# A change to a kernel

A Trainium2 kernel in raw Bass. Each change is traced through the code before it is run; then its result is given, and at the end why.

## The inputs

From the reference program:

~~~python
D_MODEL = 1024
BATCH = 1
SEQ = 512
DEPTH = 2
N_MIXERS = 2
N_POOL_LAYERS = (DEPTH + 1) // 2
N_MLA_LAYERS = DEPTH // 2
POOL_WINDOWS = (2, 4, 8, 16)
N_POOL_GROUPS = len(POOL_WINDOWS)
POOL_GROUP = D_MODEL // N_POOL_GROUPS
N_HEADS = D_MODEL // 128
QK_NOPE_DIM = 128
QK_ROPE_DIM = 64
V_HEAD_DIM = 128
Q_LORA_RANK = 3 * D_MODEL // 8
KV_LORA_RANK = D_MODEL // 8
QK_HEAD_DIM = QK_NOPE_DIM + QK_ROPE_DIM
ROPE_THETA = 10000.0
Q_BLOCK = 128
D_FF = ((8 * D_MODEL // 3 + 255) // 256) * 256
RMS_EPS = 1e-6
DEPTH_2 = 1
N_MIXERS_2 = 4
QBLOCK = 128
NORM_EPS = 1e-6
NEG_BIG = -1e30
F32 = jnp.float32
DA_HEADS = 8
DA_HEAD_DIM = 64
DA_IN_WIDTH = 3 * DA_HEADS * 2 * DA_HEAD_DIM
NSA_HEADS = 16
NSA_KV_GROUPS = 2
NSA_HEAD_DIM = 64
NSA_QBLOCK = 64
CMP_BLOCK = 32
CMP_STRIDE = 16
CMP_HIDDEN = 256
SEL_BLOCK = 64
N_SELECT = 8
WINDOW = 512
NSA_IN_WIDTH = NSA_HEADS * NSA_HEAD_DIM + 6 * NSA_KV_GROUPS * NSA_HEAD_DIM + 3 * NSA_HEADS
GDN_HEADS = 8
GDN_HEAD_DIM = 128
def setup_inputs(seed=0):
    out = dict(first_inputs(seed))
    for name, value in second_inputs(seed + 1).items():
        if name != "x":
            out[name + "_2"] = value
    return out
def setup_inputs(seed=0):
    import zlib
    import numpy as np
    out = dict(_drawn_inputs(seed))
    spreads = {}
    factors = {'mla_q_norm': 8.0,
     'mla_kv_norm': 6.359,
     'norm_ffn_2': 3.616,
     'da_q_norm_2': 3.797,
     'da_k_norm_2': 3.41,
     'da_subln_2': 3.66,
     'moe_b_group_2': 4.746,
     'moe_b_router_2': 7.007}
    for name, (base, spread) in spreads.items():
        noise = np.random.default_rng([zlib.crc32(name.encode()), seed]).standard_normal(out[name].shape)
        drawn = base * np.exp(spread * noise) if base else spread * noise
        out[name] = jnp.asarray(drawn.astype(out[name].dtype))
    for name, factor in factors.items():
        out[name] = (out[name] * factor).astype(out[name].dtype)
    return out
~~~

## The kernel

This version passes the check below. Parts that the changes do not touch are left out, as marked.

~~~python
from contextlib import ExitStack
from dataclasses import dataclass
import numpy as np
import concourse.bass as bass
from concourse import mybir
F32 = mybir.dt.float32
F32R = mybir.dt.float32r
I32 = mybir.dt.int32
U32 = mybir.dt.uint32
ALU = mybir.AluOpType
ACT = mybir.ActivationFunctionType
AX_X = mybir.AxisListType.X
P = 128
S = 512
T = S // P
D = 1024
C = D // P
# ... lines 18 to 20 left out
UNIT = 2048
SLOTS = 2
POOL_WINDOWS = (2, 4, 8, 16)
ORDER = (2, 3, 0, 1)
MLA_PARTS = ((0, 2), (2, 5), (5, 8))
H = 8
# ... lines 27 to 43 left out
FFN_UNITS = 3 * FC // 2
# ... lines 45 to 47 left out
U_DA = U_FFN1 + FFN_UNITS
U_DA_OUT = U_DA + 12
# ... lines 50 to 133 left out
def build_program(nc, stream, experts, x, positions, gains, rows, lams, router, consts, band, out, moe_rows):
    ctx = ExitStack()
    with ctx:
# ... lines 137 to 148 left out
        PS = ctx.enter_context(nc.psum_tensor("PS", [P, 8, 512], F32))
# ... lines 150 to 157 left out
        AH = sb("AH", [P, C, S], F32R)
        AL = sb("AL", [P, C, S], F32R)
        wctx = ctx.enter_context(ExitStack())
        raw = sb("raw", [P, SLOTS, UNIT], where=wctx)
        WH = sb("WH", [P, SLOTS, UNIT], F32R, where=wctx)
        WL = sb("WL", [P, SLOTS, UNIT], F32R, where=wctx)
# ... lines 164 to 166 left out
        def gain_col(name, c=0):
            a, _ = GAIN_COLS[name]
            return gain[:, a + c:a + c + 1]
# ... lines 170 to 174 left out
        unit_lo = lasting("unit_lo")
        unit_used = lasting("unit_used")
# ... lines 177 to 182 left out
        def split_hi(act, u, turn=0):
            act.wait_ge(unit_landed[u % SLOTS], 16 * (u // SLOTS + 1) + 16 * turn)
            if u >= SLOTS:
                act.wait_ge(unit_used, u - SLOTS + 1 + SLOTS * turn)
            act.activation(WH[:, u % SLOTS, :], raw[:, u % SLOTS, :], ACT.Copy).then_inc(unit_hi, 1)
        def split_lo(dve, u, turn=0):
            dve.wait_ge(unit_hi, u + 1 + SLOTS * turn)
            dve.tensor_tensor(WL[:, u % SLOTS, :], raw[:, u % SLOTS, :], WH[:, u % SLOTS, :].bitcast(F32),
                              ALU.subtract).then_inc(unit_lo, 1)
        def product(pe, acc, lhs_hi, lhs_lo, rhs_hi, rhs_lo, start, stop, resumed=False):
            pe.matmul(acc, lhs_lo, rhs_hi, start=start, stop=False, skip_group_check=resumed)
            pe.matmul(acc, lhs_hi, rhs_lo, start=False, stop=False, skip_group_check=resumed)
            return pe.matmul(acc, lhs_hi, rhs_hi, start=False, stop=stop, skip_group_check=resumed)
        def keep_busy(pe, bank, n, some=None):
# ... lines 197 to 238 left out
        def through_latent_attention(held):
# ... lines 240 to 257 left out
            down_made = sem("f0_tile_made")
            mix_row_here = sem("mla_mix_row_here")
# ... lines 260 to 264 left out
            emptied = [sem("mla_up_emptied_act"), sem("mla_up_emptied_dve")]
            with nc.Block() as block, ExitStack() as tmp:
# ... lines 267 to 273 left out
                with ExitStack() as late:
                    mix_row = sb("mla_mix_row", [P, D], where=late)
                    mix_rows_g = sb("mla_rows_g", [P, 2, D], where=late)
# ... lines 277 to 434 left out
                V = sb("V", [P, T, D], where=held)
# ... lines 436 to 503 left out
                part = sb(tag + "part", [P, 4, 256], F32, gone)
# ... lines 505 to 509 left out
        def swiglu(block, tag, u0, silu, memory, entered, meanwhile, leave):
# ... lines 511 to 554 left out
            def bank(odd, k):
                return PS[:, (0 if odd else 4) + k, 0:256]
            def output(odd, i, f_half, half):
                cols = slice(256 * half, 256 * half + 256)
# ... lines 559 to 851 left out
            def _(pool):
                def rejoin_tile(t):
                    cols = slice(t * P, t * P + P)
# ... lines 855 to 947 left out
        def mla_down(block, tmp, v, added_made, row_here, row, rows_g, mla_row, mla_row_here, angle, ang, rot, CTH, CTL,
                     krot, KN, ct_lo, kr_rotated):
            down_made = sem("mla_down_made")
            squared = sem("mla_squared")
# ... lines 952 to 1019 left out
            def _(act):
                def squares(n):
# ... lines 1022 to 1026 left out
                    act.activation(q_dn(t), q_part(t), ACT.Square, scale=Q_LORA ** -0.5,
                                   accum_out=sc[:, t, 0:1]).then_inc(squared, 1)
                    act.activation(kv_dn(t), kv_part(t), ACT.Square, scale=KV_LORA ** -0.5,
                                   accum_out=sc[:, t, 1:2]).then_inc(squared, 1)
                    act.wait_ge(squared, 2 * n + 2)
                    act.activation(sc[:, t, 2:4], sc[:, t, 0:2], ACT.Sqrt, bias=const("eps")).then_inc(rooted, 1)
                def ct_hi(n):
                    t = ORDER[n]
                    act.wait_ge(turned, n + 1)
                    act.activation(ct(CTH, t), ct_banks(t), ACT.Copy).then_inc(hi, 1)
# ... lines 1037 to 1126 left out
        def mla_up(block, tmp, CTH, CTL, ct_lo, last_turn, rot, krot, kr_rotated, QN, QR, KN, KR, V, emptied):
            made = sem("mla_up_made")
# ... lines 1129 to 1134 left out
            def wait_made(engine, n):
                if n in unit_ends:
                    engine.wait_ge(unit_used, unit_ends[n])
                else:
                    engine.wait_ge(made, n + 1 - sum(end < n for end in unit_ends))
            def bank(n):
                return PS[:, (n + 4) % 8, :]
# ... lines 1142 to 1154 left out
            def _(pe):
                for n in range(last + 1):
                    if n >= 8:
                        pe.wait_ge(emptied[n % 2], (n - 8) // 2 + 1)
                    acc = bank(n)
                    u = U_MLA + (3 if n < 4 else 4 if n < 8 else 5 if n < 12 else 6)
                    if n in (0, 4, 8, 12):
                        pe.wait_ge(unit_lo, u + 1)
# ... lines 1163 to 1177 left out
                    elif n < 24:
                        for t in range(T):
                            pe.wait_ge(rotated, 4 * (ORDER.index(t) + 1))
# ... lines 1181 to 1192 left out
                    mm.then_inc(unit_used if n in unit_ends else made, 1)
# ... lines 1194 to 1196 left out
            def _(act):
                for n in range(0, last + 1, 2):
                    wait_made(act, n)
                    dst, scale = home(n)
                    act.activation(dst, bank(n), ACT.Copy, scale=scale).then_inc(emptied[0], 1)
# ... lines 1202 to 1204 left out
            def _(dve):
                for n in range(1, last + 1, 2):
                    wait_made(dve, n)
                    dst, scale = home(n)
                    dve.tensor_scalar(dst, bank(n), scale, None, ALU.mult).then_inc(emptied[1], 1)
                    if n in (5, 9, 13):
                        split_lo(dve, U_MLA + 5 + (n - 5) // 4)
                    if n in (5, 7, 9, 11):
                        k = (n - 5) // 2
                        t = ORDER[k]
                        dve.wait_ge(emptied[0], k // 2 + 1)
                        dve.wait_ge(emptied[1], k // 2 + 1)
# ... lines 1217 to 1230 left out
        def mla_attend(block, QN, KN, QR, KR, V, O, up_emptied):
# ... lines 1232 to 1238 left out
            emptied = sem("m_emptied")
            N = H // 2 * T
            RING = 3
            with ExitStack() as tmp:
# ... lines 1243 to 1248 left out
                def _(pe):
                    def scores(i):
                        pair, q = divmod(i, T)
                        mine = slice(q * P, (q + 1) * P)
                        keys = slice(0, (q + 1) * P)
                        if i < 2:
                            pe.wait_ge(up_emptied[0], 15 + i)
                            pe.wait_ge(up_emptied[1], 15 + i)
                        else:
                            pe.wait_ge(maxed, 2 * (i - 1))
                        for m in range(2):
                            half = slice(64 * m, 64 * m + 64)
                            pe.matmul(PS[:, 2 * (i % 2) + m, keys], QR[half, pair, mine], KR[half, keys], start=True,
                                      stop=False)
                        for m in range(2):
                            h = 2 * pair + m
                            pe.matmul(PS[:, 2 * (i % 2) + m, keys], QN[:, h, mine], KN[:, h, keys], start=False,
                                      stop=True).then_inc(scored, 1)
# ... lines 1267 to 1277 left out
                    def weigh(j):
                        pair, q = divmod(j, T)
                        if j >= 2:
                            pe.wait_ge(emptied, j - 1)
# ... lines 1282 to 1298 left out
                def _(act):
                    for i in range(N + 2):
# ... lines 1301 to 1308 left out
                        if 0 <= j < N:
# ... lines 1310 to 1312 left out
                            for m in range(2):
                                act.wait_ge(turned, 2 * j + m + 1)
                                act.activation(turned_probs[:, j % 2, m, 0:w], PS[:, 4 + m, 0:w],
                                               ACT.Copy).then_inc(copied, 1)
# ... lines 1317 to 1319 left out
                def _(dve):
                    for i in range(N + 4):
# ... lines 1322 to 1335 left out
                        if 0 <= j < N:
# ... lines 1337 to 1339 left out
                            dve.tensor_tensor(O[:, q, 2 * pair * P:2 * (pair + 1) * P].rearrange("p (m d) -> p m d", m=2),
                                              PS[:, 6 + j % 2, 0:2 * P].rearrange("p (m d) -> p m d", m=2),
                                              factor[:, j, :].unsqueeze(2).broadcast_to([P, 2, P]),
                                              ALU.mult).then_inc(emptied, 1)
                        if i == 7:
                            split_lo(dve, U_MLA + 8)
        def second_swiglu_and_differential_attention(O, held):
# ... lines 1347 to 1350 left out
            made = sem("mo_made")
# ... lines 1352 to 1357 left out
            down_made = sem("f1_tile_made")
            mix_row_here = sem("da_mix_row_here")
            with nc.Block() as block, ExitStack() as later:
# ... lines 1361 to 1370 left out
                def _(pe):
# ... lines 1372 to 1376 left out
                    for d in range(2):
                        pe.wait_ge(unit_lo, u0 + d + 1)
# ... lines 1379 to 1384 left out
                def _(act):
                    for t in range(T):
                        act.wait_ge(turned, t + 1)
                        act.activation(AH[:, :, t * P:(t + 1) * P], tile_banks(t), ACT.Copy).then_inc(o_hi, 1)
# ... lines 1389 to 1391 left out
                def _(dve):
                    for t in range(T):
                        dve.wait_ge(o_hi, t + 1)
                        dve.tensor_tensor(AL[:, :, t * P:(t + 1) * P], tile_banks(t),
                                          AH[:, :, t * P:(t + 1) * P].bitcast(F32), ALU.subtract).then_inc(o_lo, 1)
# ... lines 1397 to 1399 left out
                with ExitStack() as tmp:
                    silu = sb("f1silu", [P, 2, S], F32, tmp)
                    with ExitStack() as late:
                        mix_row = sb("da_mix_row", [P, D], where=late)
                        mix_rows_g = sb("da_rows_g", [P, 2, D], where=late)
# ... lines 1405 to 1414 left out
                    def _(pe):
                        pe.wait_ge(unit_lo, u0 + 3)
                        unit_into(pe, 2, 0)
                        unit_into(pe, 2, 1)
                        pe.wait_ge(unit_lo, u0 + 4)
                        unit_into(pe, 3, 0).then_inc(made, 1)
                        unit_into(pe, 3, 1).then_inc(made, 1)
# ... lines 1422 to 1425 left out
                        unit_into(pe, 3, 2).then_inc(made, 1)
# ... lines 1427 to 1445 left out
                    def _(dve):
                        def add(t):
                            if t < T - 1:
                                dve.wait_ge(made, t + 1)
# ... lines 1450 to 1465 left out
                        split_lo(dve, U_FFN1 + 1)
# ... lines 1467 to 1469 left out
                    def load_row(sp):
                        sp.wait_ge(unit_used, U_DA - 4)
                        sp.dma_start(mix_row[:, :], rows[6:7, :].broadcast_to([P, D])).then_inc(mix_row_here, 16)
                    swiglu(block, "f1", U_FFN1, silu, memory, f,
                           {("gate", 0): lambda pe: turn_tile(pe, f, 2, 2, rows_g),
                            ("gate", 1): lambda pe: turn_tile(pe, f, 3, 3, rows_g)},
                           Leave(down_made, v, mix_rows_g, load_row, None))
                scored, weighed, made, heads_lo = differential_attention(block, later, w, v, down_made, mix_row_here, mix_row,
                                                                         mix_rows_g)
# ... lines 1479 to 1481 left out
                run_experts(block, m, *route(block, m, scored, weighed, made, heads_lo))
        def differential_attention(block, held, w, v, down_made, mix_row_here, mix_row, mix_rows_g):
            QT = sb("QT", [P, H, S], where=held)
            KT = sb("KT", [P, H, S], where=held)
            V = sb("da_V", [P, T, D], where=held)
            flat = sb("da_flat", [P, 2 * T * D], where=held)
            square = sb("da_square", [P, 2, 512], where=held)
            total = sb("da_total", [P, 2, H * T], where=held)
            stat = sb("da_head_stat", [P, 2, T, H], where=held)
            ls = sb("lam_s", [P, 8], where=held)
            unsloped = sb("da_unsloped", [P, H], where=held)
            QK = flat[:, :].rearrange("p (t n) -> p t n", t=T)
            O = flat[:, T * D:2 * T * D].rearrange("p (t d) -> p t d", t=T)
            half = flat[:, 0:T * D].rearrange("p (m n) -> p m n", m=2)
            lam_ready = sem("lam_ready")
            v_here = sem("da_emptied")
            qk_here = [sem("da_qk_emptied_act"), sem("da_qk_emptied_dve")]
            scores_read = sem("d_maxed")
            heads_out = sem("d_heads_out")
            squared = sem("d_heads_squared")
            def buffer(i, m):
                h, q = divmod(i, T)
                if q < T - 1:
                    at = 768 * (h % 2) + P * q * (q + 1) // 2
                    return half[:, m, at:at + (q + 1) * P]
# ... lines 1507 to 1515 stand in the diff
            made = sem("da_made")
            squared = sem("da_squared")
            summed = sem("da_summed")
# ... lines 1519 to 1526 left out
            half_lo = sem("da_half_lo")
            stat = sb("da_stat", [P, T, 32], where=held)
            root = sb("da_root", [P, T, 32], where=held)
            lam = sb("lam", [P, 4, 64], where=held)
# ... lines 1531 to 1537 stand in the diff
                    load_unit(sp, u)
                sp.wait_ge(w.gained, T)
                sp.wait_ge(unit_used, U_DA)
                sp.dma_start(lam[:, :, :].rearrange("p a n -> p (a n)"),
                             lams.broadcast_to([P, 256])).then_inc(lam_here, 16)
# ... lines 1543 to 1599 stand in the diff
                    act.wait_ge(turned, n + 1)
                    dst, scale = home(n)
                    act.activation(dst, PS[:, n % 4, :], ACT.Copy, scale=scale).then_inc(qk_emptied[0], 1)
                square_tile(act, w, 0, ORDER[0])
# ... lines 1604 to 1611 left out
                split_hi(act, U_DA)
# ... lines 1613 to 1615 left out
                split_hi(act, U_DA + 1)
# ... lines 1617 to 1624 left out
                for b in range(6):
                    if b == 0:
                        u = U_DA + 2
                        act.wait_ge(unit_landed[u % SLOTS], 16 * (u // SLOTS + 1))
                        act.wait_ge(unit_used, u - SLOTS + 1)
                        for half, done in ((slice(0, 1024), half_hi), (slice(1024, 2048), unit_hi)):
                            act.activation(WH[:, u % SLOTS, half], raw[:, u % SLOTS, half], ACT.Copy).then_inc(done, 1)
                    elif b < 5:
                        split_hi(act, U_DA + 2 * b + 2)
                    else:
                        act.activation(spare[:, 4:5], ident[:, 0:1], ACT.Exp).then_inc(exp_loaded, 1)
# ... lines 1636 to 1644 stand in the diff
                            act.wait_ge(made, 3 * b + k + 1)
                        else:
                            act.wait_ge(unit_used, U_DA + 2 * b + 2)
                        if b < 4:
                            if n >= 2:
                                act.wait_ge(summed, n - 1)
                            act.activation(square[:, n % 2, :], PS[:, bank(b, k), :], ACT.Square).then_inc(squared, 1)
# ... lines 1652 to 1663 stand in the diff
                        act.wait_ge(summed, 17)
                        act.activation(root[:, :, :], stat[:, :, :], ACT.Sqrt).then_inc(rooted, 1)
            @block.vector
            def _(dve):
                def normal_tile(t):
                    qk = QK[:, t, :].rearrange("p (g d) -> p g d", d=64)
                    dve.tensor_tensor(qk, qk, stat[:, t, :].unsqueeze(2).broadcast_to([P, 32, 64]),
                                      ALU.mult).then_inc(normal, 1)
                def add(n):
                    t = ORDER[n]
                    if n < T - 1:
                        dve.wait_ge(down_made, n + 1)
                    else:
                        dve.wait_ge(unit_used, U_DA)
# ... lines 1678 to 1688 left out
                dve.wait_ge(mix_row_here, 16)
                gain_tile(dve, v, 0, ORDER[0], rows_g, mix_row)
                finish(1)
                gain_tile(dve, v, 1, ORDER[1], rows_g, mix_row)
                tile_lo(dve, v, 0, ORDER[0])
                split_lo(dve, U_DA)
                add(2)
                tile_lo(dve, v, 1, ORDER[1])
                split_lo(dve, U_DA + 1)
                finish(2)
                add(3)
                gain_tile(dve, v, 2, ORDER[2], rows_g, mix_row)
                finish(3)
                tile_lo(dve, v, 2, ORDER[2])
                gain_tile(dve, v, 3, ORDER[3], rows_g, mix_row)
                tile_lo(dve, v, 3, ORDER[3])
                for b in range(5):
                    if b == 4:
# ... lines 1707 to 1709 left out
                        dve.wait_ge(emptied, 16)
                        normal_tile(0)
                        normal_tile(1)
                    if b == 0:
                        u = U_DA + 2
                        for half, ready, count, done in ((slice(0, 1024), half_hi, 1, half_lo),
                                                         (slice(1024, 2048), unit_hi, u + 1, unit_lo)):
                            dve.wait_ge(ready, count)
                            dve.tensor_tensor(WL[:, u % SLOTS, half], raw[:, u % SLOTS, half],
                                              WH[:, u % SLOTS, half].bitcast(F32), ALU.subtract).then_inc(done, 1)
                    else:
                        split_lo(dve, U_DA + 2 * b + 2)
                    if b < 4:
                        for k in range(T):
                            t = ORDER[k]
                            n = 4 * b + k
                            dve.wait_ge(squared, n + 1)
                            dve.tensor_reduce(stat[:, t, 8 * b:8 * b + 8],
                                              square[:, n % 2, :].rearrange("p (g d) -> p g d", d=64), AX_X,
# ... lines 1729 to 1736 left out
                    split_lo(dve, U_DA + 2 * b + 3)
                dve.wait_ge(lam_here, 16)
                for k in range(2):
                    dve.tensor_tensor_reduce(lam[:, 2 * k, :], lam[:, 2 * k, :], lam[:, 2 * k + 1, :], 1.0, 0.0,
                                             ALU.mult, ALU.add, ls[:, k:k + 1]).then_inc(lam_step, 1)
                dve.tensor_scalar(unsloped[:, :], const("unslope"), gain_col("da_q"), None,
                                  ALU.mult).then_inc(lam_ready, 1)
                dve.wait_ge(lam_exp, 1)
                dve.tensor_tensor(ls[:, 4:5], ls[:, 3:4], ls[:, 2:3], ALU.subtract).then_inc(lam_step, 1)
                dve.wait_ge(lam_step, 3)
                dve.tensor_scalar(ls[:, 5:6], ls[:, 4:5], -LAMBDA_INIT, None, ALU.add).then_inc(lam_ready, 1)
                dve.wait_ge(lam_ready, 1)
                for n in range(1, 16, 2):
# ... lines 1750 to 1759 stand in the diff
            combined = sem("d_combined")
            turned = sem("d_turned")
            copied = sem("d_copied")
            weighed = sem("d_weighed")
# ... lines 1764 to 1767 left out
            PARTS = (slice(0, H - 2), slice(H - 2, H))
            inverse = total[:, 1, :].rearrange("p (h q) -> p q h", q=T)
            first = total[:, 0, :].rearrange("p (h q) -> p q h", q=T)
            N = H * T
            turned_probs = sb("d_turned_probs", [P, 2, S], where=held)
            least = sb("d_least", [P, 2 * N], where=held)
            factor = sb("d_factor", [P, 2, N], where=held)
            head_junk = sb("d_head_junk", [P, T, P], where=held)
# ... lines 1776 to 1778 left out
            def _(pe):
                def scores(i):
                    h, q = divmod(i, T)
                    if i < 2:
                        pe.wait_ge(qk_here[0], 7 + i)
                        pe.wait_ge(qk_here[1], 7 + i)
                    else:
                        pe.wait_ge(maxed, 2 * (i - 1))
                    for m in range(2):
                        rows64 = slice(m * 64, m * 64 + 64)
                        pe.matmul(PS[:, 2 * (i % 2) + m, 0:(q + 1) * P], QT[rows64, h, q * P:(q + 1) * P],
                                  KT[rows64, h, 0:(q + 1) * P], start=True, stop=True).then_inc(scored, 1)
                def turn(j):
                    q = j % T
                    if j == 0:
                        pe.wait_ge(v_here, 24)
# ... lines 1795 to 1800 left out
                def weigh(j):
                    h, q = divmod(j, T)
                    pe.wait_ge(copied, j + 1)
                    if q == 0 and h >= 2:
                        pe.wait_ge(heads_out, h - 1)
                    for k in range(q + 1):
# ... lines 1807 to 1817 stand in the diff
            @block.scalar
            def _(act):
                def head_root(act, part):
                    act.wait_ge(stepped, 3 + 2 * part)
                    act.activation(stat[:, 1, :, PARTS[part]], stat[:, 0, :, PARTS[part]], ACT.Sqrt, bias=const("eps")
                                   ).then_inc(rooted, 1)
                def head_out(h):
                    act.wait_ge(weighed, T * (h + 1))
# ... lines 1826 to 1836 stand in the diff
                        act.wait_ge(turned, j + 1)
                        if j >= 2:
                            act.wait_ge(weighed, j - 1)
# ... lines 1840 to 1847 stand in the diff
                        head_root(act, 0)
                head_out(H - 1)
                head_root(act, 1)
            @block.vector
            def _(dve):
                def sum_squares(h):
                    dve.wait_ge(head_square, 3 * h + 3)
                    dve.tensor_reduce(stat[:, 0, :, h], head_junk[:, :, 0:32], AX_X, ALU.add).then_inc(squared, 1)
                dve.wait_ge(lam_ready, 2)
                for i in range(N + 6):
                    h, q = divmod(i, T)
                    if i < N:
# ... lines 1860 to 1862 left out
                        for m in range(2):
                            dve.wait_ge(scored, 2 * i + m + 1)
                            dve.tensor_tensor_reduce(buffer(i, m), PS[:, 2 * (i % 2) + m, 0:w],
                                                     const("alibi")[:, S - w:S], 2.0 ** (-8.0 * (h + 1) / H), -NEG * 1e8,
                                                     ALU.add, ALU.min, least[:, 2 * i + m:2 * i + m + 1]
                                                     ).then_inc(maxed, 1)
                    if q == 2 and 1 <= h <= H:
                        mine = slice(T * (h - 1), T * h)
# ... lines 1871 to 1873 left out
                        dve.scalar_tensor_tensor(factor[:, 0, mine], factor[:, 1, mine], ls[:, 5:6], total[:, 0, mine],
                                                 ALU.mult, ALU.mult).then_inc(factored, 1)
                        dve.wait_ge(factored, 2 * h)
                    j = i - 6
# ... lines 1878 to 1885 stand in the diff
                        dve.scalar_tensor_tensor(first, inverse, 1.0 / P, inverse, ALU.mult, ALU.mult).then_inc(stepped, 1)
                    if q == 3 and h >= 3:
                        sum_squares(h - 3)
                def mean_square(part):
                    mine = PARTS[part]
                    dve.wait_ge(stepped, 2 + 2 * part)
                    dve.wait_ge(squared, H - 1 + T if part else H - 2)
                    dve.tensor_tensor(stat[:, 0, :, mine], stat[:, 0, :, mine], first[:, :, mine], ALU.mult
                                      ).then_inc(stepped, 1)
                def factors(part):
# ... lines 1896 to 1901 left out
                    dve.wait_ge(factored, 2 * H + 1 + part)
                def normal_part(t, part):
                    o = O[:, t, :].rearrange("p (h d) -> p h d", h=H)[:, PARTS[part], :]
# ... lines 1905 to 1911 left out
                sum_squares(H - 2)
                dve.wait_ge(heads_out, H)
                dve.wait_ge(squared, H - 1)
                last = PS[:, 6 + (H - 1) % 2, :].rearrange("p (q d) -> p q d", q=T)
                for q in range(T):
                    dve.tensor_tensor_reduce(head_junk[:, q, :], last[:, q, :], head_cols(H - 1)[:, q, :], 1.0, 0.0,
                                             ALU.mult, ALU.add, stat[:, 0, q, H - 1:H]).then_inc(squared, 1)
# ... lines 1919 to 1927 left out
            def _(pool):
                for h in range(H - 1):
                    pool.wait_ge(heads_out, h + 1)
                    if h:
                        pool.wait_ge(squared, h)
# ... lines 1933 to 1940 left out
        def da_out(block, O, normal):
            made = sem("do_made")
# ... lines 1943 to 1945 left out
            u0 = U_DA_OUT
            @block.tensor
            def _(pe):
                for n, (t, part) in enumerate(((0, 0), (1, 0), (2, 0), (0, 1), (1, 1), (3, 0), (2, 1), (3, 1))):
# ... lines 1950 to 1955 left out
                    if n == 2:
                        pe.wait_ge(unit_lo, u0 + 1)
                        keep_busy(pe, 6, 7, WH[:, u0 % SLOTS, :])
            @block.scalar
            def _(act):
                for t in range(T):
# ... lines 1962 to 1968 stand in the diff
                def lo_tile(t):
                    dve.wait_ge(heads_hi, t + 1)
                    dve.scalar_tensor_tensor(AL[:, :, t * P:(t + 1) * P], tile_banks(t), gain_col("da_sub"),
                                             AH[:, :, t * P:(t + 1) * P].bitcast(F32), ALU.mult,
                                             ALU.subtract).then_inc(heads_lo, 1)
                lo_tile(0)
# ... lines 1975 to 1981 stand in the diff
            m = ExpertMemory()
            n = [0]
            def early(name, shape, dt=F32):
# ... lines 1985 to 2010 left out
            sb("expert_gap", [P, SLOTS * UNIT - n[0] // 4])
            m.WEL = sb("WEL", [P, ESLOTS, UNIT], F32R)
            m.eraw = sb("eraw", [P, ERAW, UNIT])
            with ExitStack() as before:
                m.XT = sb("moe_turned", [P, T, C, P], where=before)
            m.WEH = sb("WEH", [P, ESLOTS, UNIT], F32R)
            m.wr = sb("router_weights", [P, C, 20])
# ... lines 2018 to 2035 left out
        def route(block, m, qk_used, weighed, made, heads_lo):
# ... lines 2037 to 2067 left out
            def cols(t):
                return slice(t * P, (t + 1) * P)
            @block.sync
            def _(sp):
                sp.dma_start(m.wr[:, :, :].rearrange("p c n -> p (c n)"), router[0:P, :]).then_inc(here, 16)
                sp.dma_start(m.bias[:, :], router[P:P + 1, 0:20].broadcast_to([P, 20])).then_inc(here, 16)
                sp.wait_ge(qk_used, 2 * H * T)
                m.prefetch(sp, 0, 4)
                sp.wait_ge(weighed, H * T)
                m.prefetch(sp, 4, ERAW)
                def x_out(t):
                    sp.wait_ge(added, t + 1 if t < last else T + 1)
                    sp.dma_start(out[cols(t), :], X[:, t, :]).then_inc(x_stored, 16)
                def row_out(t):
                    sp.wait_ge(gained, t + 1)
                    sp.dma_start(moe_rows[cols(t), :], m.rows_g[:, t % 2, :]).then_inc(rows_stored[t % 2], 16)
# ... lines 2084 to 2094 left out
            def _(pe):
# ... lines 2096 to 2127 left out
                pe.wait_ge(unit_lo, u0 + 2)
# ... lines 2129 to 2134 left out
                pe.wait_ge(unit_lo, u0 + 3)
                unit_into(2, 0)
                unit_into(2, 1)
                pe.wait_ge(unit_lo, u0 + 4)
                unit_into(3, 0).then_inc(made, 1)
                unit_into(3, 1).then_inc(made, 1)
# ... lines 2141 to 2148 left out
                unit_into(3, 2).then_inc(made, 1)
# ... lines 2150 to 2159 left out
                for half in range(2):
                    for j in (6, 7):
                        mm = unit_half(3, last, j, half)
                    mm.then_inc(unit_used if half else made, 1)
# ... lines 2164 to 2190 left out
            def _(act):
                act.activation(m.before_r[:, :], const("before"), ACT.Copy).then_inc(tables, 1)
                def square(t):
# ... lines 2194 to 2204 left out
                for t in range(last):
# ... lines 2206 to 2209 left out
                    act.activation(m.XT[:, t, :, :], tile_banks(t), ACT.Copy).then_inc(copied, 1)
                square_half(0)
                act.wait_ge(x_turned, 2 * last + 1)
                act.activation(m.XT[:, last, 0:4, :], PS[:, 2 * last, :].rearrange("p (c s) -> p c s", s=P),
                               ACT.Copy).then_inc(copied, 1)
# ... lines 2215 to 2228 left out
            def _(dve):
# ... lines 2230 to 2238 left out
                def add(t):
                    dve.wait_ge(made, t + 1)
                    dve.tensor_tensor(X[:, t, :], X[:, t, :], PS[:, 2 * t:2 * t + 2, :].rearrange("p a n -> p (a n)"),
                                      ALU.add).then_inc(added, 1)
                def add_half(half):
                    if half:
                        dve.wait_ge(unit_used, u0 + 4)
                    else:
                        dve.wait_ge(made, T)
# ... lines 2248 to 2361 left out
                dve.tensor_copy(m.index[:, :], m.slot_index[:, 0, :]).then_inc(index_ready, 1)
# ... lines 2363 to 2384 left out
        def run_experts(block, m, counted, index_ready, shares_tabled, rows_stored, x_stored, act_rounds):
# ... lines 2386 to 2388 left out
            unit_lo = sem("expert_unit_lo")
# ... lines 2390 to 2405 left out
            counts, index, share, h, eraw, WEH, WEL = m.counts, m.index, m.share_now, m.h, m.eraw, m.WEH, m.WEL
# ... lines 2407 to 2413 left out
            def _(sp):
# ... lines 2415 to 2417 left out
                with nc.sync.Fori(0, final) as i:
                    following = (i + 1) % (EUNITS // ERAW)
                    for j in range(ERAW):
                        sp.wait_ge(unit_lo, ERAW * i + j + 1)
# ... lines 2422 to 2425 left out
            def _(pe):
                rounds = rounds_of(pe)
                with nc.Fori(0, rounds, engines=(mybir.EngineType.PE,), hint_back_edge=True) as r:
                    def unit(k):
                        pe.wait_ge(unit_lo, EUNITS * r + k + 1)
# ... lines 2431 to 2644 left out
        for part, w in ((0, a["ffn_w_gate"][layer]), (1, a["ffn_w_up"][layer])):
# ... lines 2646 to 2706 left out
~~~

## The check

Each version is built for the chip and then run in the instruction-level simulator with its race detector on. The run must end, and the outputs must be finite and agree with the reference within bounds. A version can fail by a data race, a semaphore race, a deadlock, NaN or inf, wrong values, a read of memory that it has not written, or a refusal by the build. The simulator fills memory that was never written with NaN and refuses most reads of bytes that still belong to an earlier tile.

## Change 1, to the kernel above

~~~diff
--- before.py
+++ after.py
@@ -1507,9 +1507,9 @@
                 if h % 2:
                     return square[:, m, :]
                 return half[:, m, 1536:2048]
-            da_in(block, held, w, v, down_made, mix_row_here, mix_row, mix_rows_g, QK, V, QT, KT, square, ls, unsloped, lam_ready, v_here, qk_here)
+            last_product, last_out = da_in(block, held, w, v, down_made, mix_row_here, mix_row, mix_rows_g, QK, V, QT, KT, square, ls, unsloped, lam_ready, v_here, qk_here)
             scored, weighed, normal = da_attend(block, QT, KT, V, O, buffer, total, stat, ls, held, lam_ready, v_here, qk_here,
-                                        scores_read, heads_out, squared)
+                                        scores_read, heads_out, squared, last_product, last_out)
             made, heads_lo, _ = da_out(block, O, normal)
             return scored, weighed, made, heads_lo
         def da_in(block, held, w, v, down_made, mix_row_here, mix_row, rows_g, QK, V, QT, KT, square, ls, unsloped, lam_ready, emptied, qk_emptied):
@@ -1531,7 +1531,7 @@
             def bank(b, n):
                 return (0 if b in (1, 3) else 4) + n
             def home(n):
-                return (QT[:, n, :], unsloped[:, n:n + 1]) if n < 8 else (KT[:, n - 8, :], gain_col("da_k"))
+                return (KT[:, n // 2, :], gain_col("da_k")) if n % 2 else (QT[:, n // 2, :], unsloped[:, n // 2:n // 2 + 1])
             @block.sync
             def _(sp):
                 for u in range(U_DA + 2, U_DA + 6):
@@ -1543,57 +1543,68 @@
                 sp.dma_start(final_row[:, :], rows[2:3, :].broadcast_to([P, D])).then_inc(moe_gain_here, 16)
                 for u in range(U_DA + 6, U_END):
                     load_unit(sp, u)
+            def part_into(pe, b, part, n):
+                t = ORDER[n]
+                u = U_DA + 2 * b + part
+                for k in range(4):
+                    if (b, part, n) == (1, 0, 0) and k == 0:
+                        pe.wait_ge(half_lo, 1)
+                    if (b, part, n) == (1, 0, 0) and k == 2:
+                        pe.wait_ge(unit_lo, u + 1)
+                    c = 4 * part + k
+                    cols = slice(k * 512, (k + 1) * 512)
+                    mm = product(pe, PS[:, bank(b, n), :], AH[:, c, t * P:(t + 1) * P], AL[:, c, t * P:(t + 1) * P],
+                                 WH[:, u % SLOTS, cols], WL[:, u % SLOTS, cols], c == 0, c == C - 1)
+                return mm
             @block.tensor
             def _(pe):
-                def part_into(b, part, n):
-                    t = ORDER[n]
-                    u = U_DA + 2 * b + part
-                    for k in range(4):
-                        if (b, part, n) == (1, 0, 0) and k == 0:
-                            pe.wait_ge(half_lo, 1)
-                        if (b, part, n) == (1, 0, 0) and k == 2:
-                            pe.wait_ge(unit_lo, u + 1)
-                        c = 4 * part + k
-                        cols = slice(k * 512, (k + 1) * 512)
-                        mm = product(pe, PS[:, bank(b, n), :], AH[:, c, t * P:(t + 1) * P], AL[:, c, t * P:(t + 1) * P],
-                                     WH[:, u % SLOTS, cols], WL[:, u % SLOTS, cols], c == 0, c == C - 1)
-                    return mm
                 pe.wait_ge(v.lo, 2)
                 pe.wait_ge(unit_lo, U_DA + 1)
-                part_into(0, 0, 0)
-                part_into(0, 0, 1)
+                part_into(pe, 0, 0, 0)
+                part_into(pe, 0, 0, 1)
                 pe.wait_ge(unit_lo, U_DA + 2)
-                part_into(0, 1, 0).then_inc(made, 1)
+                part_into(pe, 0, 1, 0).then_inc(made, 1)
                 turn_tile(pe, v, 2, ORDER[2], rows_g)
-                part_into(0, 1, 1).then_inc(made, 1)
+                part_into(pe, 0, 1, 1).then_inc(made, 1)
                 pe.wait_ge(v.lo, 3)
-                part_into(0, 0, 2)
+                part_into(pe, 0, 0, 2)
                 turn_tile(pe, v, 3, ORDER[3], rows_g)
-                part_into(0, 1, 2).then_inc(made, 1)
+                part_into(pe, 0, 1, 2).then_inc(made, 1)
                 pe.wait_ge(v.lo, 4)
-                part_into(0, 0, 3).then_inc(unit_used, 1)
-                part_into(0, 1, 3).then_inc(unit_used, 1)
+                part_into(pe, 0, 0, 3).then_inc(unit_used, 1)
+                part_into(pe, 0, 1, 3).then_inc(unit_used, 1)
                 for b in range(1, 6):
-                    for part in range(2):
+                    for part in range(2 if b < 5 else 1):
                         if b > 1 or part:
                             pe.wait_ge(unit_lo, U_DA + 2 * b + part + 1)
                         for n in range(T):
                             if b >= 2 and part == 0:
                                 pe.wait_ge(emptied, 4 * (b - 2 if b < 5 else 4) + n + 1)
-                            mm = part_into(b, part, n)
+                            mm = part_into(pe, b, part, n)
                             if n == T - 1:
                                 mm.then_inc(unit_used, 1)
                             elif part:
                                 mm.then_inc(made, 1)
                             if b == 5:
                                 pe.wait_ge(normal, T)
-                                for g in range(8 * part + 2 * n, 8 * part + 2 * n + 2):
-                                    if g >= 4:
-                                        pe.wait_ge(qk_emptied[g % 2], (g - 4) // 2 + 1)
+                                for k in range(4 * n, 4 * n + 4):
+                                    if k >= 4:
+                                        pe.wait_ge(qk_emptied[k % 2], (k - 4) // 2 + 1)
+                                    g = k // 2 + H * (k % 2)
                                     for tile in range(T):
-                                        mm = pe.transpose(PS[:, g % 4, tile * P:(tile + 1) * P],
+                                        mm = pe.transpose(PS[:, k % 4, tile * P:(tile + 1) * P],
                                                           QK[:, tile, g * P:(g + 1) * P], ident)
                                     mm.then_inc(turned, 1)
+            def last_product(pe, n):
+                if n == 0:
+                    pe.wait_ge(unit_lo, U_DA + 12)
+                part_into(pe, 5, 1, n).then_inc(unit_used if n == T - 1 else made, 1)
+            def last_out(act, k):
+                if k < T - 1:
+                    act.wait_ge(made, 15 + k + 1)
+                else:
+                    act.wait_ge(unit_used, U_DA + 12)
+                act.activation(V[:, ORDER[k], 512:1024], PS[:, bank(5, k), :], ACT.Copy).then_inc(emptied, 1)
             @block.scalar
             def _(act):
                 def qk_out(n):
@@ -1636,9 +1647,11 @@
                         act.wait_ge(lam_step, 2)
                         act.activation(ls[:, 2:4], ls[:, 0:2], ACT.Exp).then_inc(lam_exp, 1)
                         act.wait_ge(lam_ready, 1)
-                        for n in range(0, 8, 2):
+                        for n in range(0, 16, 2):
                             qk_out(n)
-                    for k in range(T):
+                        split_hi(act, U_DA_OUT)
+                        last_out(act, 0)
+                    for k in range(T if b < 5 else 0):
                         t = ORDER[k]
                         n = 4 * b + k
                         if k < T - 1:
@@ -1652,12 +1665,7 @@
                             act.activation(QK[:, t, b * 512:(b + 1) * 512], PS[:, bank(b, k), :],
                                            ACT.Copy).then_inc(emptied, 1)
                         else:
-                            act.activation(V[:, t, (b - 4) * 512:(b - 3) * 512], PS[:, bank(b, k), :],
-                                           ACT.Copy).then_inc(emptied, 1)
-                        if b == 5:
-                            qk_out(8 + 2 * k)
-                            if k == 0:
-                                split_hi(act, U_DA_OUT)
+                            act.activation(V[:, t, 0:512], PS[:, bank(b, k), :], ACT.Copy).then_inc(emptied, 1)
                     if b < 5:
                         split_hi(act, U_DA + 2 * b + 3)
                     if b == 3:
@@ -1750,10 +1758,10 @@
                     dve.wait_ge(turned, n + 1)
                     dst, scale = home(n)
                     dve.tensor_scalar(dst, PS[:, n % 4, :], scale, None, ALU.mult).then_inc(qk_emptied[1], 1)
-                    if n == 11:
-                        split_lo(dve, U_DA_OUT)
+                split_lo(dve, U_DA_OUT)
+            return last_product, last_out
         def da_attend(block, QT, KT, V, O, buffer, total, stat, ls, held, lam_ready, v_here, qk_here, maxed, heads_out,
-                      squared):
+                      squared, last_product, last_out):
             scored = sem("d_scored")
             exped = sem("d_exped")
             factored = sem("d_factored")
@@ -1807,11 +1815,21 @@
                         mm = pe.matmul(PS[:, 6 + h % 2, q * P:(q + 1) * P], turned_probs[:, j % 2, k * P:(k + 1) * P],
                                        V[:, k, h * P:(h + 1) * P], start=(k == 0), stop=(k == q))
                     mm.then_inc(weighed, 1)
+                last_product(pe, 0)
                 scores(0)
-                for i in range(N + 7):
+                scores(1)
+                last_product(pe, 1)
+                scores(2)
+                scores(3)
+                scores(4)
+                last_product(pe, 2)
+                scores(5)
+                scores(6)
+                last_product(pe, 3)
+                for i in range(6, N + 7):
                     if i + 1 < N:
                         scores(i + 1)
-                    if 0 <= i - 6 < N:
+                    if i - 6 < N:
                         turn(i - 6)
                     if 0 <= i - 7 < N:
                         weigh(i - 7)
@@ -1826,11 +1844,15 @@
                     act.activation(head_cols(h), PS[:, 6 + h % 2, :].rearrange("p (q d) -> p q d", q=T), ACT.Copy
                                    ).then_inc(heads_out, 1)
                 for i in range(N + 6):
+                    if i in (2, 5):
+                        last_out(act, (2, 5).index(i) + 1)
                     if i < N:
                         for m in range(2):
                             act.wait_ge(maxed, 2 * i + m + 1)
                             act.activation(buffer(i, m), buffer(i, m), ACT.Exp, bias=least[:, 2 * i + m:2 * i + m + 1],
                                            scale=-1.0, accum_out=total[:, m, i:i + 1]).then_inc(exped, 1)
+                    if i == 6:
+                        last_out(act, 3)
                     j = i - 6
                     if 0 <= j < N:
                         w = (j % T + 1) * P
@@ -1840,8 +1862,6 @@
                         act.activation(turned_probs[:, j % 2, 0:w], PS[:, 4 + j % 2, 0:w], ACT.Copy).then_inc(copied, 1)
                     if i % T == 3 and i // T >= 2:
                         head_out(i // T - 2)
-                    if i == 9:
-                        split_hi(act, U_DA_OUT + 1)
                     if i == N + 1:
                         act.activation(spare[:, 3:4], ident[:, 0:1], ACT.Sqrt).then_inc(rooted, 1)
                     if i == N + 4:
@@ -1878,8 +1898,6 @@
                     if 0 <= j < N:
                         dve.scalar_tensor_tensor(buffer(j, 0), buffer(j, 1), factor[:, 0, j:j + 1], buffer(j, 0),
                                                  ALU.mult, ALU.add).then_inc(combined, 1)
-                    if i == 13:
-                        split_lo(dve, U_DA_OUT + 1)
                     if i == N + 3:
                         dve.reciprocal(inverse, first).then_inc(stepped, 1)
                         dve.wait_ge(stepped, 1)
@@ -1962,7 +1980,7 @@
                     act.wait_ge(heads_turned, t + 1)
                     act.activation(AH[:, :, t * P:(t + 1) * P], tile_banks(t), ACT.Copy,
                                    scale=gain_col("da_sub")).then_inc(heads_hi, 1)
-                for d in range(2, 4):
+                for d in range(1, 4):
                     split_hi(act, u0 + d)
             @block.vector
             def _(dve):
@@ -1975,7 +1993,7 @@
                 lo_tile(1)
                 lo_tile(2)
                 lo_tile(3)
-                for d in range(2, 4):
+                for d in range(1, 4):
                     split_lo(dve, u0 + d)
             return made, heads_lo, heads_turned
         def expert_memory():
~~~

### Trace

1. The hunks, in order.
 - Call site: `da_in` now returns `last_product, last_out`, and `da_attend` receives them.
 - `home`: even n goes to QT[n//2], odd n to KT[n//2].
 - `part_into` is lifted out and takes `pe`. The PE loop for b = 5 keeps only part 0 and does all 16 transposes there, into banks 0-3.
 - `last_product` (banks 4-7; `made`, `unit_used`) and `last_out` (V columns 512:1024; `emptied`) are new.
 - ACT at b = 5: eight `qk_out`, `split_hi(U_DA_OUT)`, `last_out(0)`. The ordinary k loop is empty.
 - DVE: `split_lo(U_DA_OUT)` follows the odd evacuations.
 - Attend, PE: products are threaded between scores 0-6, and the loop starts at 6.
 - Attend, ACT: `last_out` 1, 2, 3 at i = 2, 5, 6. The splits of U_DA_OUT+1 leave attend and join `da_out` (`range(1, 4)`).

2. Does each transpose reach its destination? PE uses `g = k // 2 + H * (k % 2)`. k=0 gives g=0 (Q head 0), k=1 gives g=8 (K head 0), k=7 gives g=11 (K head 3), k=15 gives g=15 (K head 7). `home(0)` is QT[0], `home(1)` KT[0], `home(7)` KT[3] and `home(15)` KT[7]. ACT always scales with `unsloped`, behind `act.wait_ge(lam_ready, 1)`. DVE scales with the existing gain. All 16 blocks match.

3. Bank reuse in the transposes. k=4 waits `qk_emptied[0] >= 1`, which is n=0 out of bank 0. k=5 waits `qk_emptied[1] >= 1`, which is n=1 out of bank 1. k=15 waits `[1] >= 6`, which is n=11 out of bank 3. `range(0, 16, 2)` on ACT and `range(1, 16, 2)` on DVE give 8 increments each. Both are alive while PE runs part 0.

4. Can the first scores overtake the last evacuations? `scores(0)` writes banks 0 and 1 after both counts reach 7, so n=12 and n=13 are out. `scores(1)` waits 8, covering n=14 and n=15 in banks 2 and 3. Head 0 was written at the first increments, and every later head is covered by the count 8. The order holds.

5. Counts of `made`. Blocks 0 to 4 give 15. Part 0 of b=5 increments none, since `elif part` is false and n=3 takes `unit_used`. `last_product` 0, 1, 2 raise it to 16, 17, 18. `last_out` waits `15 + k + 1`, also 16, 17, 18. `unit_used`: b=0 adds 2, b=1..4 add 8, (5,0) makes U_DA+11, and `last_product(3)` makes U_DA+12, the value `last_out(3)` waits for.

6. Counts of `emptied`. Blocks 0-3 give 16, b=4 gives 20, and the four `last_out` give 24. PE part (5,0,n) waits `4*4+n+1` = 17..20 before starting bank 4+n, which b=4 filled. `turn(0)` waits 24, so it enters bank 4 only after banks 4-7 are all read. Every `weigh` comes after `turn(0)`, so V's upper half is complete and banks 6 and 7 are free.

7. Are the weights of the late product still there? Unit U_DA+11 sits in the slot opposite U_DA+10. `split_hi(U_DA_OUT)` overwrites the slot of U_DA+10 after `unit_used >= U_DA+11`, reached at (5,0,3). The matching `split_lo` waits on unit_hi and so follows. The slot of U_DA+11 is next overwritten by `split_hi(u0 + 1)`, which waits `unit_used >= U_DA+12`. `last_product(0)` waits `unit_lo >= U_DA+12`, raised by `split_lo` of U_DA+11 at b=4. AH and AL are next rewritten in `da_out`, after `heads_turned` from PE, behind all products in program order; the Trainium skill says matmuls complete in program order.

8. Does an open accumulation survive? Banks 4-7 are opened by c=0 in part 0 and closed by c=7 later. Between them PE touches banks 0-3 only. The skill page on PSUM says `first_mm` clears only the bank of its output, so partial sums in banks 4-7 keep their bits. ACT reads bank 4+k after its product's own increment, while PE writes 4+k+1 or banks 0-3, and DVE reads banks 0-3. No two engines share a bank.

9. Deadlock in the interleaving? PE order: L0, s0, s1, L1, s2, s3, s4, L2, s5, s6, L3, s7, turn(0).
 - DVE reaches attend after `split_lo(U_DA_OUT)`, which needs ACT's `split_hi`. ACT does that before `last_out(0)`, waiting only on (5,0,3).
 - ACT at i=2 waits for L1, which follows s1 and needs no exponential.
 - ACT at i=5 waits for L2, behind s4, which waits `maxed >= 6`, from DVE i=0..2.
 - ACT at i=6 takes the exponential of s6, then waits for L3, directly after s6.
 - s7 waits `maxed >= 12`, DVE i=5. DVE's first printed need of head 0's exponentials is i=6, and ACT has passed i=3 by then.
 - At j=0 ACT waits `turned >= 1`. PE's turn(0) needs count 24, raised just earlier on ACT.
 No cycle forms in the printed lines. Lines 1860-1862 and 1795-1800 are left out.

10. Is any score missed or repeated? Scores 0-6 are explicit, and i=6 issues scores(7) and turn(0), as the old loop did. From there the stream is identical. `if i - 6 < N` drops only a lower bound that i ≥ 6 meets.

11. The attend buffers alias QK through `flat`. DVE writes buffer(0) after `scored`, whose matmul follows all 16 transposes on PE. O lies in the other half of flat and is written later still. V is a separate tile, so `last_out` touches nothing aliased.

12. Removed splits. `da_out` ACT now splits u0+1, u0+2, u0+3 after the head tiles, and DVE likewise after `lo_tile(3)`. `split_hi(u0+1)` needs U_DA+12, already met. The PE wait inside `da_out` is `unit_lo >= u0+1`, raised at the end of `da_in`. The wait for u0+2 stands in route, after every head transpose on PE. `split_hi(u0+2)` waits for unit u0 to be used. Its use may interleave with u0+1, but u0+1 no longer depends on anything later. SP's final loads shift later, postponing the router loads and the prefetches behind them.

13. Names: the closures see `made`, `emptied`, `bank`, `V`, `half_lo` in `da_in`, and the return stands at that level. How `sem` and `load_unit` are written is left out; `v_here`, a similar semaphore, already crosses functions in this block.

14. Weighing: no fault was found. The riskiest new access is the late product into banks 4-7 during attention, closed by `pe.wait_ge(v_here, 24)` before `turn(0)` and by `split_hi`'s wait on U_DA+12 for its weights. The forecast is that the version passes, with remaining doubt on the hidden lines.

Verdict before the run: it passes the check (chance of passing: 88 in 100).

### Result

The version passed the check.

## Why change 1 passed

A near version deadlocked:

~~~text
DeadlockException: Deadlock detected!
simulate(): machine quiescent with 18 timeline(s) still parked — deadlock:
  The program has branches, so an instruction said to be still to come may never run.
  Core 0: PE is stuck at I-7374 (EventSemaphore, just before kernel.py:1807): da_emptied (Sem159) is 23 and must be >= 24. Everything found on this core that adds to it has run; ACT I-7731 (Activation, kernel.py:1607) is the last in program order.
  Core 0: PL is stuck at I-8232 (TensorTensor, kernel.py:1949): d_heads_out (Sem163) i
~~~

From that version to this one:

~~~diff
--- before.py
+++ after.py
@@ -1852,4 +1852,6 @@
                             act.activation(buffer(i, m), buffer(i, m), ACT.Exp, bias=least[:, 2 * i + m:2 * i + m + 1],
                                            scale=-1.0, accum_out=total[:, m, i:i + 1]).then_inc(exped, 1)
+                    if i == 6:
+                        last_out(act, 3)
                     j = i - 6
                     if 0 <= j < N:
~~~

The risky point is the late half of V and its banks. Product 3 of block 5 now runs after `scores(6)`, and bank 7 and V must be settled before `weigh` uses them. `pe.wait_ge(v_here, 24)` guards this, and v_here is the semaphore that `last_out` raises as `emptied`.

Recount: blocks 0 to 4 raise it to 20, `last_out(act, 0)` to 21, i = 2 to 22, i = 5 to 23. Only `if i == 6: last_out(act, 3)` gives 24. Placement matters too. It stands before ACT's `act.wait_ge(turned, j + 1)` for j = 0, which itself needs `turn(0)`. It waits only for `unit_used` U_DA+12 from `last_product(pe, 3)`. That product follows `scores(6)`, whose wait is `maxed` 10, met by DVE trips 0 to 4.

The near version lacks exactly those two lines. Its message shows PE stuck with da_emptied 23 where 24 is required, everything found that adds to it having run; d_heads_out then keeps Pool waiting, likely because `weigh` never follows. The rule, from the code and the message: a `wait_ge` of 24 cannot pass when only 23 increments are issued.

The trace in hindsight. The forecast was right, for the right causes. Step 6 gave the count of 24 and step 9 showed that its last increment precedes ACT's wait on `turned`; together they decided it.

Step 8 is false in "Between them PE touches banks 0-3 only". Part 0 also opens banks 5, 6 and 7 after bank 4, and `last_product` 0 to 2 close banks 4 to 6 while bank 7 is open. The partial sums still survive, since the PSUM skill page limits the `first_mm` clear to the output's own bank. Step 8 also says that PE writes bank 4+k+1 or banks 0-3 while ACT reads bank 4+k. No wait limits it so: PE may already be at a later product's bank, and it returns to a bank that ACT reads only from `turn(0)` on, behind the count of 24.

Step 9 says that ACT's `split_hi(U_DA_OUT)` waits only on (5,0,3). The function also waits on `unit_landed` for that unit's load.

Steps 9, 12 and 13 rested partly on left-out lines, namely lines 1795-1800 and 1860-1862, `load_unit`, `sem` and part of `da_out`. The pass settles those doubts for the checker only; behaviour on a chip was not run.

To carry over. When the last products of a phase move into the next phase's loop, count every increment toward the wait that used to close the phase, and check that the engine giving the final increment reaches it before its own wait on what that wait releases.
